# A change to a kernel

A Trainium2 kernel in raw Bass. Each change is traced through the code before it is run; then its result is given, and at the end why.

## The inputs

From the reference program:

~~~python
D_MODEL = 1024
BATCH = 1
SEQ = 256
DEPTH = 2
N_A = DEPTH // 2
N_B = DEPTH - N_A
HEAD_DIM = 64
CHUNK = 128
N_SG = 12
SG_WIDTH = N_SG * HEAD_DIM
DIL_PAIRS = ((128, 1), (512, 4), (2048, 16))
HEADS_PER_DIL = 4
N_DIL_HEADS = HEADS_PER_DIL * len(DIL_PAIRS)
DIL_Q_WIDTH = N_DIL_HEADS * HEAD_DIM
DIL_OUT_WIDTH = HEADS_PER_DIL * HEAD_DIM
N_MEM = 256
MEM_HEADS = 4
MEM_WIDTH = MEM_HEADS * HEAD_DIM
N_EXPERTS = 16
N_EXPERT_GROUPS = 4
EXPERTS_PER_GROUP = N_EXPERTS // N_EXPERT_GROUPS
TOP_K = 2
D_EXPERT = 1024
MOE_BLOCK = 128
ALPHA = (2 * DEPTH) ** 0.25
BETA = (8 * DEPTH) ** -0.25
LN_EPS = 1e-5
ATT_SCALE = 1.0 / math.sqrt(HEAD_DIM)
DEPTH_2 = 1
GRID_W = 64
MEM_LEN = 256
N_BRANCHES = 3
RET_HEADS = 4
RET_QK_DIM = 128
RET_V_DIM = 256
RET_CHUNK = 128
ROPE_BASE = 10000.0
NA_HEADS = 8
NA_HEAD_DIM = 64
NA_ROWS = 8
NA_COLS = 16
XA_HEADS = 4
XA_HEAD_DIM = 128
MOE_GROUPS = 4
MOE_EXPERTS_PER_GROUP = 4
MOE_TOP_K = 2
MOE_D_FF = 512
RMS_EPS = 1e-6
GN_EPS = 1e-5
def setup_inputs(seed=0):
    out = dict(first_inputs(seed))
    for name, value in second_inputs(seed + 1).items():
        if name != "x":
            out[name + "_2"] = value
    return out
def setup_inputs(seed=0):
    import zlib
    import numpy as np
    out = dict(_drawn_inputs(seed))
    spreads = {}
    factors = {'sg_ln_g': 8.0,
     'sg_ln_b': 2.734,
     'ret_norm_gain_2': 37.502,
     'na_rpb_2': 21.359,
     'g_mem_2': 8.0,
     'b_router_expert_2': 64.0,
     'g_final_2': 8.733,
     'g_ffn_2': 6.824,
     'b_router_group_2': 7.82}
    for name, (base, spread) in spreads.items():
        noise = np.random.default_rng([zlib.crc32(name.encode()), seed]).standard_normal(out[name].shape)
        drawn = base * np.exp(spread * noise) if base else spread * noise
        out[name] = jnp.asarray(drawn.astype(out[name].dtype))
    for name, factor in factors.items():
        out[name] = (out[name] * factor).astype(out[name].dtype)
    return out
~~~

## The kernel

This version passes the check below. Parts that the changes do not touch are left out, as marked.

~~~python
import math
import numpy as np
import concourse.bass as bass
# ... lines 4 to 9 stand in the diff
P = 128
T, D = 256, 1024
TC, DC = T // P, D // P
DEPTH = 2
# ... lines 14 to 21 left out
N_EXP, N_GRP, PER_GRP = 16, 4, 4
# ... lines 23 to 28 left out
PIECE = CHUNK
RAW = RING
CAP = P // 2
LAST = (5, 5, 2)
MORE = T // CAP - 1
BANKS = 4
ROWS = 4
C_IDENT, C_FLIP, C_BEFORE, C_ONES, C_IOTA = 0, 128, 256, 384, 512
# ... lines 37 to 39 left out
def constants():
# ... lines 41 to 49 left out
    c[:, C_IOTA:C_IOTA + P] = np.arange(P)[None] % CAP
# ... lines 51 to 63 left out
    half = RET_QK // 2
# ... lines 65 to 74 left out
L0 = dict(memN=8960, memT=0, sgw=4096, swT=5632, u=7424, gv=8960, qmT=10496, oT=2048, p=11008, pT=12032, bs=14336)
L1 = dict(dist=8192, oT=1536, qT=2560, kT=4096, v=5632, qmT=7168)
L1_MEM = dict(p=(13568, 14080), pT=(15104, 7680))
L1_DIL = dict(p=(0, 9728), pT=(11264, 10496, 13568, 12800))
# ... lines 79 to 81 left out
XA = dict(H=0, mv=2048, qT=3072, gate=4096, p=6144, oT=7168, pT=0)
NA = dict(qT=3072, kT=6144, v=2048, gate=4096, p=11264, oT=7168, pT=0)
RET = dict(q=0, k=1024, qT=2048, kT=3072, v=4096, rg=6144, D=8192, sd=10240, tmp=11264, y=0, yT=4096, gate=2048)
W_AB, W_ROPE = 14336, 15360
W_CENTERED = 11520
W_RANK = 2816
# ... lines 88 to 94 stand in the diff
    from contextlib import ExitStack
    with ExitStack() as ctx:
# ... lines 97 to 111 stand in the diff
        br = sb("br", [P, TC, 16])
        br2 = sb("br2", [P, TC, 20])
        dec = sb("dec", [P, 8])
        stats = sb("stats", [P, 8, 6])
# ... lines 116 to 124 left out
        sel = sb("sel", [P, TC, N_EXP])
        gates = sb("gates", [P, TC, N_EXP])
        slot_main = sb("slot_main", [P, TC, N_EXP])
        slot_more = sb("slot_more", [P, TC, N_EXP])
# ... lines 129 to 131 left out
        psum_all = ctx.enter_context(nc.psum_tensor("psum", [P, 8, 512], F32))
        psum = [psum_all[:, i, :] for i in range(8)]
        RB = {"v": psum[0:4], "a": psum[4:8]}
        sems = {}
        def S(name):
            if name not in sems:
                sems[name] = ctx.enter_context(nc.semaphore(name))
            return sems[name]
        def W(at, *shape):
            n = int(np.prod(shape))
            ap = work[:, at:at + n]
            if len(shape) == 1:
                return ap
            names = "abc"[:len(shape)]
            return ap.rearrange(f"p ({' '.join(names)}) -> p {' '.join(names)}", **dict(zip(names, shape)))
        ident = con[:, C_IDENT:C_IDENT + P]
        flip = con[:, C_FLIP:C_FLIP + P]
        before = con[:, C_BEFORE:C_BEFORE + P]
        ones = con[:, C_ONES:C_ONES + P]
        iota = con[:, C_IOTA:C_IOTA + P]
# ... lines 152 to 184 left out
        class Attention:
            tasks = scores = turned = outs = 0
            def __init__(self, heads, dv, p, pT, order=(0, 1), sources=1):
                self.pairs = [(t, (h, h + 1)) for h in range(0, heads, 2) for t in order]
                self.dv, self.sources = dv, sources
                self.first, self.p_at, self.pT_at, self.out0 = Attention.tasks, p, pT, Attention.outs
                self.scored, self.upto, self.bank = {}, {}, {}
                for n in range(len(self.pairs)):
                    for first in range(0, sources, self.together(n)):
                        for a_ in range(2):
                            Attention.scores += min(self.together(n), sources - first) if sources > 1 else 0
                            self.scored[n, first, a_] = Attention.scores
# ... lines 197 to 200 left out
            def width(self, n):
                return T if self.sources == 1 else P * (self.pairs[n][0] + 1)
            def together(self, n):
                return 512 // self.width(n)
            def tiles(self, n):
                return self.sources * self.width(n) // P
            def task(self, n, a_):
                return self.first + 2 * n + a_
# ... lines 209 to 218 left out
        att_n = Attention(NA_HEADS, HD, [NA["p"], NA["p"] + 512], [NA["pT"] + 512 * k for k in range(4)])
        def plus(a, b):
            return a + b if not isinstance(a, int) else b + a
# ... lines 222 to 227 stand in the diff
                self.pieces = 3 * self.nq * N_EXP
                E = N_EXP
                order = []
                for k in range(RING + 1):
                    order += [RING + m for m, at in enumerate(joining) if at == k]
                    order += [(n0 + k) % RING] if k < RING else []
                latest = {place: k - len(order) for k, place in enumerate(order)}
# ... lines 235 to 243 left out
                self.on_ring = [i for i, place in enumerate(self.place) if place < RING]
                self.chunks = len(self.on_ring)
                self.joined = max([i for i, place in enumerate(self.place) if place >= RING], default=-1) + 1
                self.per = dict(used=self.pieces, silu=E, h=E, t_full=E, hT=E, y=E, pick=2 * E, pickg=2 * E, gathered=E, xe=E,
                                pick_turned=E, pickT=E, scattered=4, shift=1, piece=16 * self.pieces // RAW, tail=16)
                times = MORE if more else 1
                self.before = {k: sum(o.per[k] for o in before) * times for k in self.per}
            def sem(self, name):
                return S(("more_" if self.more else "moe_") + name)
            def base(self, p):
                return {k: self.before[k] if p is None else p * self.per[k] + self.before[k] for k in self.per}
            def skip(self, eng, names):
                for name in names.split():
                    eng.sem_inc(self.sem(name), MORE * self.per[name])
            def at(self, matrix, e, q):
                nq = self.nq
                if matrix == "gate":
                    return q if e == 0 else nq + 3 * nq * (e - 1) + nq + q
# ... lines 262 to 267 stand in the diff
                return self.sem("piece%d" % self.place[i]), plus(16 * (i // RAW + 1), B["piece"]) if self.more else self.landed[i]
            def again(self, eng, one):
                with eng.Fori(0, MORE) as p:
                    one(self, p, 0, N_EXP)
        phases, extras = [], []
        n_at = 0
        starts = []
        for tag, stream, width in (("0", stream_0, 1024), ("1", stream_1, 1024), ("2", stream_2, 512)):
            starts.append(n_at)
            n_at += len(stream)
            if width == 1024:
# ... lines 279 to 285 stand in the diff
        landed, count = {}, [0] * RING
        def note(n, parts):
            count[n % RING] += 16 * parts
            landed[n] = count[n % RING]
        for s0, stream in zip(starts, (stream_0, stream_1, stream_2)):
            for k, parts in enumerate(stream):
# ... lines 292 to 297 stand in the diff
            emptied = {"v": [], "a": []}
            made = {}
            def bank(r, product=None, by=None):
# ... lines 301 to 304 left out
                if by is None:
                    key = product + "_" + r
                    made[key] = made.get(key, 0) + 1
                    by = (S(key), made[key])
                emptied[r].append(by)
                return RB[r][j % BANKS]
            def lend(product=None, by=None):
                if by is None:
                    made[product + "_v"] = made.get(product + "_v", 0) + 1
                    by = (S(product + "_v"), made[product + "_v"])
# ... lines 315 to 320 left out
            def wait_made(product):
                for r in "va":
                    if product + "_" + r in made:
                        pe.wait_ge(S(product + "_" + r), made[product + "_" + r])
# ... lines 325 to 329 left out
            def turn(src, tiles, product, norm=None, rings="va", loaded=None, between=None, which=range(TC), banks=None):
                for t in which:
# ... lines 332 to 335 left out
                    if norm is not None:
                        pe.wait_ge(S("norm"), NORM_AT[norm] - TC + 1 + t)
# ... lines 338 to 379 left out
            def scores(A, n, q, keys, bias=None):
                t, heads = A.pairs[n]
                width = A.width(n)
# ... lines 383 to 397 left out
            def turn_weights(A, n):
# ... lines 399 to 401 left out
                for first in range(0, blocks, 4):
                    m = min(4, blocks - first)
                    b = bank("a", "att_pT")
                    for k in range(m):
                        ins = pe.transpose(b[:, k * P:(k + 1) * P], p[:, (first + k) * P:(first + k + 1) * P], ident)
                    full("a", ins)
            def values(A, n, v):
                pe.wait_ge(S("att_pT_a"), max(A.upto[n], A.upto[n + 1]))
                b = bank("v", by=(S("att_o"), A.out(n)))
                for m in (n, n + 1):
# ... lines 412 to 416 left out
                    for k, a_ in steps:
                        o = b[a_ * HD:(a_ + 1) * HD, t * P:(t + 1) * P] if A.dv == HD else b[:, a_ * T + t * P:a_ * T + (t + 1) * P]
                        ins = pe.matmul(o, lhsT=v(heads[a_], *divmod(k, tiles // A.sources)), rhs=pT[:, a_ * tiles + k, :],
# ... lines 420 to 424 left out
            def route(w, n, k, meanwhile=None):
# ... lines 426 to 428 left out
                for t in range(TC):
                    for e in "va":
                        pe.wait_ge(S("xT_" + e), made["xT_" + e] - (TC - 1 - t))
# ... lines 432 to 435 left out
                by = (S("slots"), k)
# ... lines 437 to 443 left out
            def drain(r, first=BANKS):
                for by in emptied[r][-BANKS:][:first]:
                    pe.wait_ge(*by)
            def by_tiles(ws, act, k, product, order=None, ready=None):
                done = {}
                for t in range(TC):
                    for half, w in enumerate(ws):
# ... lines 451 to 454 left out
            def keep(k, last):
                for t in range(TC):
                    for half in range(2):
                        by_rows = x[:, t, half * 512:(half + 1) * 512].rearrange("p (j n) -> p n j", j=ROWS)
                        ins = pe.matmul(psum[2 * t + half].rearrange("p (n j) -> p n j", j=ROWS), lhsT=alpha_ident, rhs=by_rows, start=False, stop=last)
# ... lines 460 to 466 stand in the diff
                    pe.matmul(psum[n], lhsT=ident, rhs=acc[:, n // 2, n % 2, :], start=True, stop=False)
            def close(k):
                for n in range(2 * TC):
                    pe.matmul(psum[n], lhsT=zeros, rhs=con[:, 0:512], start=False, stop=True).then_inc(phases[k].sem("scattered"), 1)
            def experts(ph, p, first, end, closing=False):
# ... lines 472 to 487 stand in the diff
                    pe.wait_ge(*ph.there(i, B))
                    return ph.room(i)
                def in_halves(to, n, lhsT, w, first, last):
                    for half in range(2):
                        ins = pe.matmul(to[half * CAP:(half + 1) * CAP, 0:n], lhsT=lhsT, rhs=w[:, half * n:(half + 1) * n], start=first, stop=last)
                    return ins
                def up(matrix, to, e, chunks):
                    per = PIECE // ph.width
                    for c in chunks:
                        q, b = divmod(c, per)
# ... lines 498 to 505 stand in the diff
                    for c in range(2 * F // P):
                        q, b = divmod(c, 4)
                        if b == 0:
                            w = piece("down", e, q).rearrange("p (b n) -> p b n", b=4)
                        if b == 2 and ph.at("down", e, q) == ph.pieces - 1 and not ph.more:
                            pe.wait_ge(sem("tail"), 16 + B["tail"])
                        half, j = divmod(c, F // P)
                        ins = in_halves(y_bank, 512, hT[:, j, half, :], w[:, b, :], c == 0, c == 2 * F // P - 1)
                        if b == 3:
                            ins.then_inc(sem("used"), 1)
                def scatter(e):
                    pe.wait_ge(sem("y"), plus(e + 1, B["y"]))
                    pe.wait_ge(sem("pickT"), plus(e + 1, B["pickT"]))
                    for t in range(TC):
                        for half in range(2):
                            rows_h = slice(half * CAP, (half + 1) * CAP)
                            ins = pe.matmul(psum[2 * t + half], lhsT=pickT[rows_h, t, :], rhs=y[rows_h, :],
                                            start=(e == 0 and not ph.more and ph is not phases[-1]), stop=(e == N_EXP - 1 and closing))
                            if e == N_EXP - 1 and closing:
                                ins.then_inc(sem("scattered"), 1)
                def turn_h(e):
                    pe.wait_ge(sem("h"), plus(e + 1, B["h"]))
                    for c in range(F // P):
                        ins = pe.transpose(y_bank[:, c * P:(c + 1) * P], h[:, c * P:(c + 1) * P], ident)
                    ins.then_inc(sem("t_full"), 1)
                def turn_pick(e):
                    pe.wait_ge(sem("pickg"), plus(2 * (e + 1), B["pickg"]))
# ... lines 533 to 544 stand in the diff
                    up("gate", g_bank, 0, halves[0])
                    gather_next(-1)
                    up("gate", g_bank, 0, halves[1])
                for e in range(first, end):
                    if e > 0:
                        pe.wait_ge(sem("pickT"), plus(e, B["pickT"]))
                    up("up", u_bank, e, range(DC))
                    if e < N_EXP - 1:
                        pe.wait_ge(sem("silu"), plus(e + 1, B["silu"]))
                        up("gate", g_bank, e + 1, halves[0])
                    if e == 1 and not ph.more:
                        drain("v")
                    if e > 0:
# ... lines 558 to 563 stand in the diff
                    if e < N_EXP - 1:
                        up("gate", g_bank, e + 1, halves[1])
                    pe.wait_ge(sem("hT"), plus(e + 1, B["hT"]))
                    down(e)
                if end == N_EXP:
                    scatter(N_EXP - 1)
            def expert_layer(k):
                ph = phases[k]
                drain("a")
                for m, i in enumerate(ph.on_ring[-RING:]):
                    freed[ph.n0 + ph.chunks - RING + m] = (ph.sem("used"), ph.before["used"] + i + 1)
                early = N_EXP - LAST[k]
                experts(ph, None, 0, early)
                fills = pe.value_load(fullest[0:1, 0:1])
                if k < DEPTH:
                    with pe.If(fills > CAP):
                        experts(ph, None, early, N_EXP)
                        extras[k].again(pe, experts)
                        keep(k, True)
                    with pe.Else():
                        extras[k].skip(pe, "used gathered t_full pick_turned")
                        experts(ph, None, early, N_EXP, closing=True)
                else:
                    with pe.If(fills <= CAP):
                        extras[k].skip(pe, "used gathered t_full pick_turned")
                        experts(ph, None, early, N_EXP, closing=True)
                    with pe.Else():
                        experts(ph, None, early, N_EXP)
                        extras[k].again(pe, experts)
                        close(k)
                if k < 2:
                    at = len(emptied["v"]) - BANKS
                    for j in range(at, at + BANKS):
# ... lines 597 to 648 left out
            pe.wait_ge(S("norm"), NORM_AT["gv"])
# ... lines 650 to 840 left out
            turn(W(RET["q"], TC, 512), 4, "rqk")
            turn(W(RET["k"], TC, 512), 4, "rqk")
            wait_made("rqk")
            wait_made("rv")
            qT, kT, v, sd = W(RET["qT"], 4, T), W(RET["kT"], 4, T), W(RET["v"], TC, D), W(RET["sd"], 2, TC, T)
# ... lines 846 to 862 left out
            yT = W(RET["yT"], DC, T)
            turn(W(RET["y"], TC, D), DC, "oT", "gn")
            wait_made("oT")
            join(yT, DC, n); n += 2
# ... lines 867 to 872 stand in the diff
            turn(x, DC, "xT", "ffn", which=[1], rings="Aa")
            pe.wait_ge(S("wr2_in"), 64)
            route(wr2, 20, 3, lambda: keep_going(4, psum[7]))
            expert_layer(2)
        @block.scalar
        def _(act):
# ... lines 879 to 895 left out
            def turn(dst, tiles, product, between=None):
                for job in range(1, tiles // 2, 2):
                    t, j = divmod(job, tiles // 4)
# ... lines 899 to 915 left out
            def turn_weights(A, n):
# ... lines 917 to 920 left out
                for first in range(0, blocks, 4):
                    m = min(4, blocks - first)
                    empty(pT[:, first:first + m, :].rearrange("p b k -> p (b k)"), "att_pT", n=m * P)
# ... lines 924 to 932 left out
                    act.activation(rsm[:, 3, :], rsm[:, 2, :], ACT.Exp).then_inc(S("logit_exp"), 1)
            def experts(ph, p, first, end):
                sem, B = ph.sem, ph.base(p)
# ... lines 936 to 950 stand in the diff
                    gate(0)
                for e in range(first, end):
                    act.wait_ge(sem("t_full"), plus(e + 1, B["t_full"]))
# ... lines 954 to 961 stand in the diff
                    act.copy(y, y_bank).then_inc(sem("y"), 1)
            def expert_layer(k):
                early = N_EXP - LAST[k]
                experts(phases[k], None, 0, early)
                act.wait_ge(S("slots"), k + 1)
                fills = act.value_load(fullest[0:1, 0:1])
                with act.If(fills > CAP):
                    experts(phases[k], None, early, N_EXP)
                    extras[k].again(act, experts)
                with act.Else():
                    extras[k].skip(act, "silu hT y pickT xe")
                    experts(phases[k], None, early, N_EXP)
            def square(src, junk, c):
                act.activation(junk, src, ACT.Square, accum_out=var8[:, c:c + 1]).then_inc(S("squared"), 1)
# ... lines 976 to 1005 left out
            for c in range(TC):
                square(mem2[c], W(W_JUNK[c], D), c)
# ... lines 1008 to 1039 left out
            for c in range(TC):
                act.wait_ge(S("norm"), NORM_AT["ln2_1"] - TC + 1 + c)
# ... lines 1042 to 1077 left out
            act.wait_ge(S("joined_v"), 4)
# ... lines 1079 to 1093 left out
            Dm = W(RET["D"], RET_HEADS, TC * T)
# ... lines 1095 to 1097 left out
            v, rg, y = W(RET["v"], TC, D), W(RET["rg"], TC, D), W(RET["y"], TC, D)
# ... lines 1099 to 1102 left out
            turn(W(RET["qT"], 4, T), 4, "rqk")
            turn(W(RET["kT"], 4, T), 4, "rqk")
            for h in range(RET_HEADS):
                empty(y[:, :, h * RET_V:(h + 1) * RET_V], "ret_y")
            gate = W(RET["gate"], TC, D)
            for half in range(2):
                nat(gate[:, :, half * 512:(half + 1) * 512], 512, "gate", ACT.Sigmoid)
            turn(W(RET["yT"], DC, T), DC, "oT")
# ... lines 1111 to 1128 stand in the diff
            took = [0]
            counted = {"dve_step": 0, "centered": 0, "squared": 0, "rstd": 0, "att": 0, "sc": 0}
            def bank():
                took[0] += 1
# ... lines 1133 to 1153 left out
            def turn(dst, tiles, product):
                for job in range(0, tiles // 2, 2):
                    t, j = divmod(job, tiles // 4)
# ... lines 1157 to 1160 left out
            def variance(at, var, eps, scale=None):
                if scale is None:
                    dve.tensor_scalar(var8[:, at], var, eps, None, ALU.add).then_inc(S("var"), 1)
                else:
                    dve.tensor_scalar(var8[:, at], var, scale, eps, ALU.mult, ALU.add).then_inc(S("var"), 1)
# ... lines 1166 to 1168 left out
            def moments(n, srcs):
                steps([dve.bn_stats(stats[:, 2 * n + k, :], src) for k, src in enumerate(srcs)])
# ... lines 1171 to 1175 left out
            def to_rows(dst, src, scalar, param, op1):
                for half in range(2):
# ... lines 1178 to 1180 left out
                    ins.then_inc(S("norm" if half else "dve_step"), 1)
                counted["dve_step"] += 1
            def layer_norm(src, dst, width, slot, params, measured=False, from_psum=False, tiles=range(TC), via=None):
                w = width // 2
                g, b = prm[:, slot, 0, 0:width], prm[:, slot, 1, 0:width]
                for c in tiles:
# ... lines 1187 to 1191 left out
                    if c == 0:
                        dve.wait_ge(S(f"prm{slot}_in"), params)
                    if from_psum:
                        for half in range(2):
                            cs = slice(half * w, (half + 1) * w)
                            dve.scalar_tensor_tensor(out=dst[:, c, cs], in0=src(c, half), scalar=mv8[:, c, 0:1], in1=g[:, cs],
                                                     op0=ALU.subtract, op1=ALU.mult).then_inc(S("centered"), 1)
# ... lines 1199 to 1205 left out
                    if via is None:
                        dve.scalar_tensor_tensor(out=dst[:, c, :], in0=dst[:, c, :], scalar=rstd[:, c:c + 1], in1=b,
                                                 op0=ALU.mult, op1=ALU.add).then_inc(S("norm"), 1)
# ... lines 1209 to 1212 left out
            def rms_norm(src, dst, g, ready=None, by_row=False):
                for c in range(TC):
# ... lines 1215 to 1222 left out
                    else:
                        dve.scalar_tensor_tensor(out=dst(c), in0=src(c), scalar=rstd[:, c:c + 1], in1=g,
                                                 op0=ALU.mult, op1=ALU.mult).then_inc(S("norm"), 1)
            def peaks(A, n, slopes=None, dist=None):
# ... lines 1227 to 1229 left out
                else:
                    src = [A.p(n)[:, a_, :] for a_ in range(2)]
                    width = A.width(n)
                    if n >= len(A.p_at):
                        dve.wait_ge(S("att_pT_a"), A.upto[n - len(A.p_at)])
                    for first in range(0, A.sources, A.together(n)):
                        for a_ in range(2):
                            b = bank()
                            for g in range(first, min(A.sources, first + A.together(n))):
                                dve.scalar_tensor_tensor(out=src[a_][:, g * width:(g + 1) * width], in0=dist[:, g, t, 0:width],
                                                         scalar=slopes(g, heads[a_]), in1=b[:, (g - first) * width:(g - first + 1) * width],
# ... lines 1241 to 1261 left out
            def rank4(*pairs):
                todo, at = [], W_RANK
                for v, r in pairs:
# ... lines 1265 to 1267 left out
                    not_less, more = (W(at + k * n, n).rearrange("p (g i j) -> p g i j", i=4, j=4) for k in range(2))
                    at += 2 * n
# ... lines 1270 to 1280 left out
            def slots(k):
# ... lines 1282 to 1285 left out
                step(dve.tensor_scalar(slot_main[:], r, -1.0, None, ALU.add))
                def count():
                    dve.tensor_scalar(slot_more[:], r, -1.0, None, ALU.add)
# ... lines 1289 to 1295 stand in the diff
                dve.tensor_copy(lgt, b[:, 0:32]).then_inc(S("logits_read"), 1)
                dve.wait_ge(S("logits_read"), k)
                step(dve.tensor_reduce(rsm[:, 2, 0:2], lgt.rearrange("p (c e) -> p c e", c=TC), AX.X, ALU.max))
# ... lines 1299 to 1321 left out
                return slots(k)
            def route_2(k):
# ... lines 1324 to 1332 left out
                for c in range(TC):
                    todo.append(dve.tensor_scalar(rsm[:, 2, 4 * c:4 * c + 4], lgrp[:, c, :], rsm[:, 0, c:c + 1], None, ALU.subtract))
                    todo.append(dve.tensor_tensor(groups(rt[:, 2, 16 * c:16 * c + 16]), lexp[:, c],
                                                  rsm[:, 1, 4 * c:4 * c + 4].unsqueeze(2).to_broadcast([P, 4, 4]), ALU.subtract))
# ... lines 1337 to 1351 left out
                                        ALU.mult, ALU.mult) for c in range(TC))
                return slots(k)
            def experts(ph, p, first, end, count=None):
# ... lines 1355 to 1369 stand in the diff
                    for c in range(TC):
                        dve.tensor_scalar(pickg[:, c, :], iota, ph.slots[:, c, e:e + 1], gates[:, c, e:e + 1],
                                          ALU.is_equal, ALU.mult).then_inc(sem("pickg"), 1)
                if ph.more:
                    dve.tensor_scalar(slot_more[:], slot_more[:], -float(CAP), None, ALU.add).then_inc(sem("shift"), 1)
                    dve.wait_ge(sem("shift"), plus(1, B["shift"]))
                if first == 0:
                    mark(0)
# ... lines 1378 to 1380 left out
                    mark(1)
                for e in range(first, end):
                    dve.wait_ge(sem("silu"), plus(e + 1, B["silu"]))
                    dve.wait_ge(sem("used"), plus(ph.at("up", e, ph.nq - 1) + 1, B["used"]))
                    j = F // P
# ... lines 1386 to 1393 stand in the diff
                early = N_EXP - LAST[k]
                experts(phases[k], None, 0, early, count)
                dve.wait_ge(S("slots"), k + 1)
                fills = dve.value_load(fullest[0:1, 0:1])
                with dve.If(fills > CAP):
                    experts(phases[k], None, early, N_EXP)
                    extras[k].again(dve, experts)
                with dve.Else():
                    extras[k].skip(dve, "h pick pickg shift")
                    experts(phases[k], None, early, N_EXP)
            def summed(k):
                def part(c, half):
                    dve.wait_ge(phases[k].sem("scattered"), 4 * k + 2 * c + half + 1)
                    return psum[2 * c + half]
                return part
# ... lines 1409 to 1440 left out
            def add_residual(scale, then=None):
                for t in range(TC):
                    for half in range(2):
                        b, xs = residual(half, t)
                        if scale == 1.0:
                            ins = dve.tensor_tensor(acc[:, t, half * 512:(half + 1) * 512], xs, b[:], ALU.add)
# ... lines 1447 to 1496 left out
            def join(gate_at):
# ... lines 1498 to 1500 left out
                for half in range(2):
                    for t in range(TC):
                        cs = slice(half * 512, (half + 1) * 512)
                        b = bank()
                        if joins[0] == 1:
                            dve.tensor_tensor(comb[:, t, cs], b[:], gate[:, t, cs], ALU.mult).then_inc(S("joined_v"), 1)
                        else:
                            step(dve.tensor_tensor(gate[:, t, cs], b[:], gate[:, t, cs], ALU.mult))
                            dve.tensor_tensor(comb[:, t, cs], comb[:, t, cs], gate[:, t, cs], ALU.add).then_inc(S("joined_v"), 1)
                dve.wait_ge(S("joined_v"), 4 * joins[0])
# ... lines 1511 to 1604 left out
            for n, (t, vs) in enumerate(cells):
                ins = dve.tensor_scalar(y[:, t, vs], y[:, t, vs], rstd[:, n:n + 1], None, ALU.mult)
                ins.then_inc(S("norm" if n % RET_HEADS == RET_HEADS - 1 else "dve_step"), 1)
# ... lines 1608 to 1619 left out
            for c in range(TC):
# ... lines 1621 to 1625 left out
                for half in range(2):
# ... lines 1627 to 1629 left out
                    ins.then_inc(S("norm" if half else "dve_step"), 1)
# ... lines 1631 to 1633 left out
        def _(pool):
# ... lines 1635 to 1648 left out
            def load(k):
                if k >= 2:
                    pool.wait_ge(S("norm"), NORM_AT[last_use[k - 2]])
                for which, width, src in loads[k]:
                    pool.dma_start(prm[:, k % 2, which, 0:width], bc(src)).then_inc(S(f"prm{k % 2}_in"), 16)
# ... lines 1654 to 1664 left out
            for b in range(2):
                for w, at, n in ((a["w_router_group_2"][0], 0, 4), (a["w_router_expert_2"][0], 4, 16)):
                    pool.dma_start(wr2[:, 4 * b:4 * b + 4, at:at + n], w[b * 512:(b + 1) * 512, :].rearrange("(p j) n -> p j n", p=P)).then_inc(S("wr2_in"), 16)
# ... lines 1668 to 1675 left out
            def root(name, n=1):
                for c in range(TC if n == 1 else 1):
                    done[0] += 1
                    pool.wait_ge(S("var"), done[0])
                    if name != NORM_ORDER[0]:
                        pool.wait_ge(S("norm"), NORM_AT[name] - 2 * TC + 1 + c if n == 1 else NORM_AT[name] - TC)
# ... lines 1682 to 1692 left out
            root("ln1_1")
# ... lines 1694 to 1706 left out
            pool.wait_ge(S("rpb_in"), 16 * 2 * NA_HEADS)
            for h in range(NA_HEADS):
                pool.tensor_tensor(table[:, h], table[:, h], namask.unsqueeze(1).to_broadcast([P, 6, GRID_W]), ALU.add).then_inc(S("na_table"), 1)
            load(7)
# ... lines 1711 to 1716 stand in the diff
            sp.dma_start(ident, a["const"][:, C_IDENT:C_IDENT + P]).then_inc(S("ident_in"), 16)
            for t in range(TC):
                sp.dma_start(W(L0["memN"], TC, D)[:, t, :], a["mem"][0, t * P:(t + 1) * P, :]).then_inc(S(f"mem{t}_in"), 16)
            def fill(n, parts):
                if n >= RING:
                    sp.wait_ge(*freed[n - RING])
                for (at, src), sem in zip(parts, ("first_k_in", "first_v_in") if n == 0 else [f"slot{n % RING}"] * 2):
                    dst = ring[:, n % RING, at:at + src.shape[1] * src.shape[2]].rearrange("p (c n) -> p c n", c=src.shape[1])
                    sp.dma_start(dst, src).then_inc(S(sem), 16)
# ... lines 1726 to 1732 stand in the diff
                    i = ph.at(matrix, e, q)
                    if ph.last[i] >= 0:
                        sp.wait_ge(sem("used"), plus(ph.last[i] + 1, B["used"]))
                    elif ph.place[i] >= RING:
                        for cleared in clear[phases.index(ph), ph.place[i] - RING]:
                            sp.wait_ge(*cleared)
                    elif not ph.more:
                        sp.wait_ge(*freed[ph.n0 + ph.on_ring.index(i) - RING])
                    if matrix == "down":
                        src, j = ph.wd[e, q * 512:(q + 1) * 512, :], ph.cols // P
                    else:
                        n = P * PIECE // ph.width
                        src, j = (ph.wg if matrix == "gate" else ph.wu)[e, q * n:(q + 1) * n, :], 4
# ... lines 1746 to 1749 left out
                    else:
                        for half, name in enumerate(("piece%d" % ph.place[i], "tail")):
                            part = src[:, half] if src.shape[1] > 1 else src[:, 0, half * 2048:(half + 1) * 2048]
                            sp.dma_start(ph.room(i)[:, half * 2048:(half + 1) * 2048], part).then_inc(sem(name), 16)
                for q in range(ph.nq):
                    load("gate", 0, q)
                for e in range(N_EXP):
                    for q in range(ph.nq):
                        load("up", e, q)
                    if e < N_EXP - 1:
# ... lines 1760 to 1763 left out
                if ph.more:
                    sp.wait_ge(sem("used"), plus(ph.per["used"], B["used"]))
                    sp.sem_inc(sem("loaded"), 1)
            for k, (s0, stream) in enumerate(zip(starts, (stream_0, stream_1, stream_2))):
                for m, parts in enumerate(stream):
# ... lines 1769 to 1774 left out
                ph, more = phases[k], extras[k]
                expert_stream(ph, None)
                sp.wait_ge(S("slots"), k + 1)
                fills = sp.value_load(fullest[0:1, 0:1])
                with sp.If(fills > CAP):
                    sp.wait_ge(ph.sem("used"), ph.before["used"] + ph.per["used"])
                    more.again(sp, expert_stream)
                with sp.Else():
                    for m in range(RAW):
                        sp.sem_inc(more.sem(f"piece{m}"), MORE * more.per["piece"])
            for c in range(TC):
                sp.wait_ge(S("norm"), NORM_AT["final"] - TC + 1 + c)
# ... lines 1787 to 1807 left out
~~~

## The check

Each version is built for the chip and then run in the instruction-level simulator with its race detector on. The run must end, and the outputs must be finite and agree with the reference within bounds. A version can fail by a data race, a semaphore race, a deadlock, NaN or inf, wrong values, a read of memory that it has not written, or a refusal by the build. The simulator fills memory that was never written with NaN and refuses most reads of bytes that still belong to an earlier tile.

## Change 1, to the kernel above

~~~diff
--- before.py
+++ after.py
@@ -4,6 +4,7 @@
 from concourse import mybir
 from concourse.alu_op_type import AluOpType as ALU
 F32 = mybir.dt.float32
+F32R = mybir.dt.float32r
 I32 = mybir.dt.int32
 ACT = mybir.ActivationFunctionType
 AX = mybir.AxisListType
@@ -88,7 +89,9 @@
 W_MORE_RING = 3328
 MORE_RING = 3
 AHEAD = 40
-MOE = dict(h=0, silu=512, y=1024, hT=1536, pick=2048, pickg=2304, pickT=2560, acc=4224)
+MOE = dict(h=0, silu=512, y=1024, hT=1536, pick=2048, pickg=2560, pickT=2816)
+W_ACC = 0
+W_SQUARES = 2048
 NORM_ORDER = ["gv", "ln1_0", "ln2_0", "mem", "ln1_1", "ln2_1", "mix", "gn", "ffn", "final"]
 NORM_AT = {name: 2 * (n + 1) for n, name in enumerate(NORM_ORDER)}
 def build(nc, a, out):
@@ -97,15 +100,22 @@
         def sb(name, shape, dt=F32):
             return ctx.enter_context(nc.sbuf_tensor(name, shape, dt))
         ring = sb("ring", [P, RING, CHUNK])
+        x_at = nc.sbuf_base
         x = sb("x", [P, TC, D])
         xT = sb("xT", [P, DC, T])
         xe = xT[:].rearrange("p c t -> p (c t)").rearrange("p (b c s) -> p b c s", b=2, c=DC)
+        mkv_at = nc.sbuf_base
         mkv = sb("mkv", [P, DEPTH, 2, 512])
         prm = sb("prm", [P, 2, 2, D])
         con = sb("con", [P, C_N])
+        work_at = nc.sbuf_base
         work = sb("work", [P, W_N])
+        x_hi = nc.alloc_sbuf_tensor_at("x_hi", [P, TC, D], F32R, offset=mkv_at)
+        x_lo = nc.alloc_sbuf_tensor_at("x_lo", [P, TC, D], F32R, offset=x_at)
+        pick_4 = nc.alloc_sbuf_tensor_at("pick_4", [P, TC, 4 * CAP], F32R, offset=work_at + 4 * MOE["pick"])
         memT2 = mkv[:].rearrange("p l k (c t) -> p (l k c) t", t=T)
         mk2 = prm[:, 0, 1, :].rearrange("p (c t) -> p c t", t=T)
+        xq = [m.rearrange("p (c s) -> p c s", c=DC) for m in (xT[:].rearrange("p c t -> p (c t)"), prm[:, 1].rearrange("p k d -> p (k d)"))]
         mem2 = [prm[:, 0, 1, :], mkv[:, 0].rearrange("p k n -> p (k n)")]
         wr = sb("wr", [P, DC, 16])
         wr2 = sb("wr2", [P, DC, 20])
@@ -222,6 +232,7 @@
         class Pass:
             def __init__(self, wg, wu, wd, width, n0, slots, before, more, joining=()):
                 self.wg, self.wu, self.wd, self.width, self.n0 = wg, wu, wd, width, n0
+                self.group = 4 if width == 512 else 2
                 self.slots, self.more = slots, more
                 self.nq = D * width // (P * PIECE)
                 self.cols = width // 2
@@ -262,6 +273,17 @@
                 if matrix == "up":
                     return nq + 3 * nq * e + q
                 return nq + 3 * nq * e + (2 * nq if e < N_EXP - 1 else nq) + q
+            def pick(self):
+                return pick_4 if self.group == 4 else W(MOE["pick"], TC, P)
+            def burst(self, e):
+                return divmod(self.group + e + 1, self.group)
+            def tokens(self, g, part):
+                per = DC // self.group
+                to = xq[g % 2] if self.group == 4 else xe[:, g % 2]
+                return to[:, part * per:(part + 1) * per, :]
+            def token(self, e, c):
+                at = e % self.group * CAP
+                return (xq[e // 4 % 2] if self.group == 4 else xe[:, e // 2 % 2])[:, c, at:at + CAP]
             def room(self, i):
                 return ring[:, self.place[i], :] if self.place[i] < RING else W(W_MORE_RING + (self.place[i] - RING) * CHUNK, CHUNK)
             def there(self, i, B):
@@ -279,7 +301,7 @@
                 wg, wu, wd = (a[k][int(tag)] for k in ("w_gate", "w_up", "w_down"))
             else:
                 wg, wu, wd = (a[k][0].rearrange("g e r c -> (g e) r c") for k in ("w_exp_gate_2", "w_exp_up_2", "w_exp_down_2"))
-            ph = Pass(wg, wu, wd, width, n_at, slot_main, phases, False, {"0": (3, 3, 5), "1": (4, 4, 5), "2": ()}[tag])
+            ph = Pass(wg, wu, wd, width, n_at, slot_main, phases, False, {"0": (3, 3, 5), "1": (4, 4, 5), "2": (4, 2, 4)}[tag])
             extras.append(Pass(wg, wu, wd, width, 0, slot_more, extras, True))
             phases.append(ph)
             n_at += ph.chunks
@@ -292,6 +314,7 @@
                 note(s0 + k, len(parts) if s0 + k > 0 else 0)
         freed = {}
         lent = []
+        combined = []
         @block.tensor
         def _(pe):
             taken = {"v": 0, "a": 0}
@@ -460,7 +483,7 @@
                         if last:
                             ins.then_inc(phases[k].sem("scattered"), 1)
             def keep_first():
-                acc = W(MOE["acc"], TC, 2, 512)
+                acc = W(W_ACC, TC, 2, 512)
                 for n in range(2 * TC):
                     pe.wait_ge(S("z_v"), 9 + n)
                     drain("v", n + 1)
@@ -472,16 +495,19 @@
                 sem, B = ph.sem, ph.base(p)
                 g_bank, u_bank, y_bank, m_bank = psum[4:8]
                 h, y, hT = W(MOE["h"], 512), W(MOE["y"], 512), W(MOE["hT"], 4, 2, CAP)
-                pick, pickg, pickT = W(MOE["pick"], TC, P), W(MOE["pickg"], TC, P), W(MOE["pickT"], TC, P)
+                pick, pickg, pickT = ph.pick(), W(MOE["pickg"], TC, P), W(MOE["pickT"], TC, P)
                 F = ph.cols
                 halves = range(DC // 2), range(DC // 2, DC)
-                def gather(g, half, to):
-                    pe.wait_ge(sem("pick"), plus(4 * (g + 1), B["pick"]))
-                    for c in range(4):
-                        at = (4 * half + c) * P
-                        for t in range(TC):
-                            ins = pe.matmul(to[:, c * P:(c + 1) * P], lhsT=x[:, t, at:at + P], rhs=pick[:, t, :],
-                                            start=(t == 0), stop=(t == TC - 1))
+                n_group = N_EXP // ph.group
+                def gather(g, part, to):
+                    pe.wait_ge(sem("pick"), plus(2 * ph.group * (g + 1), B["pick"]))
+                    n, width = DC // ph.group, ph.group * CAP
+                    terms = [(src, t) for t in range(TC) for src in ((x_hi, x_lo) if ph.group == 4 else (x,))]
+                    for c in range(n):
+                        at = (n * part + c) * P
+                        for k, (src, t) in enumerate(terms):
+                            ins = pe.matmul(to[:, c * width:(c + 1) * width], lhsT=src[:, t, at:at + P], rhs=pick[:, t, :],
+                                            start=(k == 0), stop=(k == len(terms) - 1))
                     ins.then_inc(sem("gathered"), 1)
                 def piece(matrix, e, q):
                     i = ph.at(matrix, e, q)
@@ -498,8 +524,7 @@
                         if b == 0:
                             piece(matrix, e, q)
                         w = ph.room(ph.at(matrix, e, q))[:, b * ph.width:(b + 1) * ph.width]
-                        lhsT = xe[:, e // 2 % 2, c, e % 2 * CAP:(e % 2 + 1) * CAP]
-                        ins = in_halves(to, F, lhsT, w, c == 0, c == DC - 1)
+                        ins = in_halves(to, F, ph.token(e, c), w, c == 0, c == DC - 1)
                         if b == per - 1:
                             ins.then_inc(sem("used"), 1)
                 def down(e):
@@ -533,12 +558,24 @@
                     for t in range(TC):
                         ins = pe.transpose(u_bank[:, t * P:(t + 1) * P], pickg[:, t, :], ident)
                     ins.then_inc(sem("pick_turned"), 1)
-                def gather_next(e):
-                    g, half = (e + 3) // 2, (e + 1) % 2
-                    if g < N_EXP // 2:
-                        pe.wait_ge(sem("xe"), plus(2 * g + half, B["xe"]))
-                        gather(g, half, m_bank)
-                if first == 0:
+                def gather_next(e, to=m_bank):
+                    g, part = ph.burst(e)
+                    if g < n_group:
+                        pe.wait_ge(sem("xe"), plus(ph.group * g + part, B["xe"]))
+                        gather(g, part, to)
+                if first == 0 and ph.group == 4:
+                    pe.wait_ge(S("x_lo"), TC)
+                    gather(0, 0, m_bank)
+                    gather(0, 1, y_bank)
+                    gather(0, 2, u_bank)
+                    pe.wait_ge(sem("xe"), plus(2, B["xe"]))
+                    up("gate", g_bank, 0, range(2))
+                    gather(0, 3, m_bank)
+                    up("gate", g_bank, 0, range(2, 4))
+                    pe.wait_ge(sem("xe"), plus(4, B["xe"]))
+                    up("gate", g_bank, 0, range(4, DC))
+                    gather_next(-1, y_bank)
+                elif first == 0:
                     gather(0, 0, m_bank)
                     gather(0, 1, y_bank)
                     pe.wait_ge(sem("xe"), plus(1, B["xe"]))
@@ -558,6 +595,8 @@
                         scatter(e - 1)
                     if e == N_EXP - 1 and closing and ph is not phases[-1]:
                         keep(phases.index(ph), False)
+                    if e == 0 and ph.group == 4:
+                        pe.wait_ge(sem("xe"), plus(5, B["xe"]))
                     turn_h(e)
                     turn_pick(e)
                     gather_next(e)
@@ -867,6 +906,7 @@
             wait_made("joined")
             turn(W(W_COMB, TC, D), DC, "xT")
             wait_made("xT")
+            combined.extend((S("xT_" + r), made["xT_" + r]) for r in "va")
             freed[n], freed[n + 1] = by_tiles([as_cols(n), as_cols(n + 1)], lambda c: xT[:, c, :], DC, "z"); n += 2
             keep_first()
             turn(x, DC, "xT", "ffn", which=[0], rings="a")
@@ -936,15 +976,22 @@
                 F = ph.cols
                 silu, y, hT, pickT = W(MOE["silu"], 512), W(MOE["y"], 512), W(MOE["hT"], 512), W(MOE["pickT"], T)
                 g_bank, u_bank, y_bank, m_bank = psum[4:8]
-                def tokens(g, half, of):
-                    act.wait_ge(sem("gathered"), plus(2 * g + half + 1, B["gathered"]))
-                    act.copy(xe[:, g % 2, 4 * half:4 * half + 4, :], of.rearrange("p (c s) -> p c s", c=4)).then_inc(sem("xe"), 1)
+                def tokens(g, part, of):
+                    act.wait_ge(sem("gathered"), plus(ph.group * g + part + 1, B["gathered"]))
+                    act.copy(ph.tokens(g, part), of.rearrange("p (c s) -> p c s", c=DC // ph.group)).then_inc(sem("xe"), 1)
                 def gate(e):
                     act.wait_ge(sem("used"), plus(ph.at("gate", e, ph.nq - 1) + 1, B["used"]))
                     if e > 0:
                         act.wait_ge(sem("h"), plus(e, B["h"]))
                     act.activation(silu[:, 0:F], g_bank[:, 0:F], ACT.Silu).then_inc(sem("silu"), 1)
-                if first == 0:
+                if first == 0 and ph.group == 4:
+                    tokens(0, 0, m_bank)
+                    tokens(0, 1, y_bank)
+                    tokens(0, 2, u_bank)
+                    tokens(0, 3, m_bank)
+                    gate(0)
+                    tokens(1, 0, y_bank)
+                elif first == 0:
                     tokens(0, 0, m_bank)
                     tokens(0, 1, y_bank)
                     tokens(1, 0, m_bank)
@@ -954,8 +1001,8 @@
                     act.copy(hT[:, 0:F], y_bank[:, 0:F]).then_inc(sem("hT"), 1)
                     act.wait_ge(sem("pick_turned"), plus(e + 1, B["pick_turned"]))
                     act.copy(pickT, u_bank[:, 0:T]).then_inc(sem("pickT"), 1)
-                    if e < N_EXP - 3:
-                        tokens((e + 3) // 2, (e + 1) % 2, m_bank)
+                    if e + 1 < N_EXP - ph.group:
+                        tokens(*ph.burst(e), m_bank)
                     if e < N_EXP - 1:
                         gate(e + 1)
                     act.wait_ge(sem("used"), plus(ph.at("down", e, ph.nq - 1) + 1, B["used"]))
@@ -1111,18 +1158,21 @@
             turn(xT, DC, "xT")
             for c in range(TC):
                 act.wait_ge(S("z_v"), 4 * 2 + 2 * (c + 1))
-                square(W(MOE["acc"], TC, D)[:, c, :], W(RET["y"], TC, D)[:, c, :], c)
+                square(W(W_ACC, TC, D)[:, c, :], (W(W_SQUARES, D), prm[:, 1, 0, :])[c], c)
             for j in range(0, DC, 4):
                 empty(xT[:, j:j + 4, 0:P], "xT")
             took[0] += 1
             empty(xT[:, 4:8, P:2 * P], "xT")
             took[0] += 2
+            for c in range(TC):
+                act.wait_ge(S("norm"), NORM_AT["ffn"] - TC + 1 + c)
+                act.copy(x_hi[:, c, :], x[:, c, :]).then_inc(S("x_hi"), 1)
             routed(3)
             expert_layer(2)
             for c in range(TC):
                 for half in range(2):
                     act.wait_ge(phases[2].sem("scattered"), 4 * 2 + 2 * c + half + 1)
-                    act.activation(W(MOE["acc"], TC, 2, 512)[:, c, half, :], psum[2 * c + half], ACT.Square,
+                    act.activation(W(W_MORE_RING, TC, 2, 512)[:, c, half, :], psum[2 * c + half], ACT.Square,
                                    accum_out=att_sum[:, 2 * c + half:2 * c + half + 1]).then_inc(S("squared"), 1)
         @block.vector
         def _(dve):
@@ -1289,7 +1339,7 @@
                     step(dve.tensor_reduce(fullest_f[:], b[:, 32:48], AX.X, ALU.max))
                     dve.tensor_copy(fullest[:], fullest_f[:]).then_inc(S("slots"), 1)
                 return count
-            acc = W(MOE["acc"], TC, D)
+            acc = W(W_ACC, TC, D)
             def route_1(k):
                 b = bank()
                 lgt, e, nm, sm = rt[:, 0, :], rt[:, 1, :], rsm[:, 0, 0:2], rsm[:, 1, 0:2]
@@ -1355,15 +1405,15 @@
                 sem, B = ph.sem, ph.base(p)
                 F = ph.cols
                 silu, h = W(MOE["silu"], 512), W(MOE["h"], 512)
-                pick, pickg = W(MOE["pick"], TC, P), W(MOE["pickg"], TC, P)
+                pick, pickg = ph.pick(), W(MOE["pickg"], TC, P)
                 u_bank = psum[5]
                 def mark(g):
                     if g > 0:
-                        dve.wait_ge(sem("gathered"), plus(2 * g, B["gathered"]))
-                    for n in range(2):
+                        dve.wait_ge(sem("gathered"), plus(ph.group * g, B["gathered"]))
+                    for n in range(ph.group * g, ph.group * (g + 1)):
                         for c in range(TC):
-                            dve.tensor_scalar(pick[:, c, n * CAP:(n + 1) * CAP], iota[:, 0:CAP], ph.slots[:, c, 2 * g + n:2 * g + n + 1],
-                                              None, ALU.is_equal).then_inc(sem("pick"), 1)
+                            at = n % ph.group * CAP
+                            dve.tensor_scalar(pick[:, c, at:at + CAP], iota[:, 0:CAP], ph.slots[:, c, n:n + 1], None, ALU.is_equal).then_inc(sem("pick"), 1)
                 def mark_gated(e):
                     if e > 0:
                         dve.wait_ge(sem("pick_turned"), plus(e, B["pick_turned"]))
@@ -1386,8 +1436,8 @@
                     dve.tensor_tensor(by_rows(h[:, 0:F], j), in_order(silu[:, 0:F], j), in_order(u_bank[:, 0:F], j), ALU.mult).then_inc(sem("h"), 1)
                     if e < N_EXP - 1:
                         mark_gated(e + 1)
-                    if e % 2 == 0 and e < N_EXP - 4:
-                        mark(e // 2 + 2)
+                    if (e + 2) % ph.group == 0 and e + 2 < N_EXP - ph.group:
+                        mark((e + 2) // ph.group + 1)
                 if end == N_EXP:
                     dve.wait_ge(sem("pick_turned"), plus(N_EXP, B["pick_turned"]))
             def expert_layer(k, count):
@@ -1711,6 +1761,9 @@
             load(8)
             root("gn", 8)
             root("ffn")
+            for c in range(TC):
+                pool.wait_ge(S("x_hi"), c + 1)
+                pool.tensor_tensor(x_lo[:, c, :], x[:, c, :], x_hi[:, c, :].bitcast(F32), ALU.subtract).then_inc(S("x_lo"), 1)
             root("final")
         @block.sync
         def _(sp):
@@ -1726,7 +1779,8 @@
             mixed = [(S("mix"), N_SG // 2), (S("att_o"), att_0.out(2))]
             attended = [(S("att_o"), att_d.out(2))]
             clear = {(0, 0): mixed, (0, 1): mixed, (0, 2): [(S("norm"), NORM_AT["ln1_0"])],
-                     (1, 0): attended, (1, 1): attended, (1, 2): [(S("norm"), NORM_AT["ln1_1"])]}
+                     (1, 0): attended, (1, 1): attended, (1, 2): [(S("norm"), NORM_AT["ln1_1"])],
+                     (2, 0): [(S("joined_v"), 4 * 3)], (2, 1): [(S("norm"), NORM_AT["gn"])], (2, 2): combined}
             def expert_stream(ph, p, first=0, end=N_EXP):
                 sem, B = ph.sem, ph.base(p)
                 def load(matrix, e, q):
~~~

### Trace

1. Hunks in order.
   - F32R is named.
   - MOE offsets: pick 2048, pickg 2560, pickT 2816; acc becomes `W_ACC = 0`; `W_SQUARES = 2048`.
   - `x_hi` aliases mkv, `x_lo` aliases x, `pick_4` aliases work at 2048. `xq` is xT and `prm[:, 1]`.
   - Pass gains `group` (4 for width 512, else 2), `pick`, `burst`, `tokens`, `token`. Phase 2 joins (4, 2, 4).
   - PE: `keep_first`, `gather`, `up`, `gather_next`, the prologue, an `xe` wait at e == 0, and `combined`.
   - ACT: tokens, prologue, square targets, x_hi copies.
   - DVE: acc, `mark` and its trigger. Pool: x_lo. SP: three `clear` entries.

2. Sizes. x_hi needs 2·1024·4 = 8192 bytes and mkv holds 2·2·512·4 = 8192. x_lo equals x. pick_4 is 2·256 = 512 floats, 2048..2560; pickg runs to 2816 and pickT to 3072, below 3328. `xq` is 8·256 = 2048 floats, and `prm[:, 1]` is 2·1024. No sized tensor is added.

3. Operands of the new matmul. `lhsT=src[:, t, at:at + P]` with x_hi or x_lo, and `rhs=pick[:, t, :]` from pick_4, are all F32R with N = 256 and fp32 PSUM output. Two 256-column results fill 512 columns, one bank. ACT writes x_hi, Pool writes x_lo and DVE writes pick_4 under their F32R names. Pool reads and writes SBUF only. Group 2 keeps x and an F32 pick. Since pick holds 0 or 1, hi plus lo restores x closely.

4. Does Pool overwrite x while someone reads it? Pool waits `S("x_hi"), c + 1`. ACT copies x_hi after its last `empty(xT[:, 4:8, P:2 * P], "xT")`, which follows the final transpose of x by PE. The Trainium skill's TensorE page says matmuls complete in program order, so the DVE-emptied transpose before it is finished too. The norm waits are 18-2+1+c = 17 and 18. Later the residual sits in PSUM through `keep_first`, and `keep` is not run for k = 2. The printed lines show no other reader of x.

5. Group counts. n_group = 4, with four gathers each: 16 = E. Pick increments are 4·4·2 = 32 = 2E. burst(-1) = (1,0), burst(0) = (1,1), burst(3) = (2,0), burst(10) = (3,3), burst(11) = (4,0). PE gathers for g < 4, so through e = 10; ACT runs for `e + 1 < 12`, also through 10. For group 2, divmod(e+3, 2) and `e + 1 < 14` equal the old forms.

6. Prologue. PE gathers to m, y, u. `xe >= 2` frees m_bank and supplies parts 0 and 1, hence c 0..3. Gather (0,3) goes to m. `xe >= 4` precedes c 4..7 and covers the ACT reads of y and u. Gather (1,0) goes to y_bank, and ACT reads it there after gate(0). `up` to u_bank comes after `xe >= 4`. `turn_h(0)` writes y_bank only after `xe >= 5`. With per = 4096/512 = 8, the split ranges call `piece` once, at c = 0, and increment used once, at c = 7.

7. Can DVE and PE block each other? mark(1) waits gathered 4, which is gather (0,3) and needs only xe 2. Gather (1,0) waits pick 16, supplied by mark(1). mark(2) runs at e = 2 and waits gathered 8, issued by gather_next(2) after turn_pick(2), which needs pickg 6 from mark_gated(2) at e = 1. mark(3) runs at e = 6. At e = 10, 12 < 12 is false. No cycle appears. The deferred count feeding `slots` is left out in part, but drain("a") stands before every gather as before.

8. Are token buffers overwritten early? tokens(2,0) at e = 3 writes xq[0] after gathered 9; PE issued that gather after gate 3 and up 3, the last readers of group 0. For the last group, e = 11 has no gather_next, yet gate 12 reads part 3, token count 16. PE waits silu 12 there; ACT does tokens(3,3) before gate(11), and the ScalarE queue is strict FIFO in the skill's PSUM page. In between, e = 3 waits xe 8 before its second half. Ordered.

9. xT as xq[0]: the router reads xT on PE before any gather, so ACT's first write follows. prm slot 1: any gain still needed for ffn or final there would be damaged. load(7) fills slot 1 and load(8) fills slot 0. ACT's square for c = 1 overwrites `prm[:, 1, 0, :]` before the ffn norm, and tokens overwrite the whole slot afterwards. The load table and the gain arguments are left out, so no printed line shows a conflict and none closes it entirely.

10. acc at 0: RET y lived there and was turned to yT before z. `keep_first` reads acc on PE before gathers and gate matmuls, so silu and h at 0..1024 come later. Square c = 0 at 2048..3072 covers the RET gate, consumed by the third join before z. W_RANK at 2816 overlaps pickT, but ranks precede pickg on DVE and pickT follows pick_turned.

11. Joining slots are 4096 floats, since a piece is two 2048 halves: 3328..7424, 7424..11520, 11520..15616. Slot 1 is reached first (at 2). Does gn clear it? It holds the rg tail, D, sd and the start of tmp; yT stops at 6144, and y is turned straight after gn, so gating is finished. Slot 0 waits joined_v 12 = 4·3, past gate and yT. Slot 2 waits both xT counts after comb was turned. acc no longer lies in slot 0. `combined` is filled in the tensor block, before sync builds.

12. Final squares go to 3328..5376. ACT waits scattered per bank; PE finished all piece reads before the last scatter, so the streamed weights there are dead.

13. More pass: the prologue repeats with B offsets. The previous pass ends with DVE waiting pick_turned 16, so pick_4 is free, and scatter(15) waited y and pickT, freeing y_bank and u_bank. The skip totals per name still match 16 gathers and 16 xe. x_lo stays at TC.

14. Forecast: a pass. The riskiest new access is Pool's in-place x_lo over x, closed by ACT's x_hi copy standing after the last xT empty. What remains open is the unseen gain layout behind prm slot 1, which would give wrong values.

Verdict before the run: it passes the check (chance of passing: 73 in 100).

### Result

The version passed the check.

## Why change 1 passed

A near version failed with a data race:

~~~text
RaceCondition: Single-core race (core 0)
WRITE(work) without proper synchronization with prior op READ(work) which is PE instruction #4455, but this WRITE is only synchronized with PE instructions through #4454.
Prior Instruction I-9179 :  PE Matmult out=[dt.float32@psum_set+1536:[[4096, 128], [1, 512]]] in=[dt.float32@work_set+1000448:[[15616, 64], [1, 512]], dt.float32@work_set+1002368:[[15616, 64], [1, 128]]] start_tensor_calc=False stop_tensor_calc=True tile_size=(64, 128) tile_position=(64, 0)  update:S[moe_scattered]++1
[cut]
~~~

From that version to this one:

~~~diff
--- before.py
+++ after.py
@@ -1173,5 +1173,5 @@
                 for half in range(2):
                     act.wait_ge(phases[2].sem("scattered"), 4 * 2 + 2 * c + half + 1)
-                    act.activation(W(W_ACC, TC, 2, 512)[:, c, half, :], psum[2 * c + half], ACT.Square,
+                    act.activation(W(W_MORE_RING, TC, 2, 512)[:, c, half, :], psum[2 * c + half], ACT.Square,
                                    accum_out=att_sum[:, 2 * c + half:2 * c + half + 1]).then_inc(S("squared"), 1)
         @block.vector
~~~

The place that could most easily have broken is the junk output of the last squares. ACT squares one PSUM bank as soon as `phases[2].sem("scattered"), 4 * 2 + 2 * c + half + 1` is met, while PE may still run the scatters of later banks. Those scatters read `y` at work 1024..1536 and `pickT` at 2816..3072.

With `W_ACC = 0`, the near version's write for c = 1, half = 0 covers 1024..1536, exactly `y`. Its wait is 11, which covers the scatters only up to bank 2. The message names the next matmul, #4455. Its output at 1536 is bank 3. With rows of 15616, 1000448 is partition 64, column 1024 (`y`), and 1002368 is partition 64, column 2944 (`pickT`, t = 1). The write was ordered only through #4454.

This version writes at `W(W_MORE_RING, TC, 2, 512)`, 3328..5376. That touches neither operand. The weight piece placed there was read by PE before the last scatter, in program order. The kernel before the change was protected by `acc=4224`.

The rule is that an engine's compute write needs a wait covering every earlier read of its bytes by another engine. It comes from the message and the code.

On a chip. No chip run of this version is shown, and a pass in the simulator leaves that open.

The trace in hindsight. The forecast was right. Step 12 decided the critical place, but only in part: it placed the squares at 3328..5376 and closed them against the streamed weights. It never set them against `y` at 1024 or `pickT` at 2816, which the remaining scatters still read. Step 14 named Pool's x_lo as the riskiest access instead. Steps 3 to 8 recount correctly: pick 32, gathered 9 for tokens(2,0), norm 17 and 18. Step 9 rested on the left-out gain table, and step 7 on the partly left-out count; the pass settles both for the simulator only. No step asked who last read mkv before x_hi; the pass settles that for the simulator too.

To carry over. When a scratch output moves and its write waits on one bank of a multi-bank result, compare its new range with the operands that the matmuls into the later banks still read.
